# A change to a kernel

A Trainium2 kernel in raw Bass. Each change is traced through the code before it is run; then its result is given, and at the end why.

## The inputs

From the reference program:

~~~python
D_MODEL = 1024
BATCH = 1
SEQ = 256
DEPTH = 2
GRID_W = 64
CTX_LEN = 256
N_MIXERS = 4
Q_BLOCK = 128
CHUNK = 64
ROPE_THETA = 10000.0
NORM_EPS = 1e-6
N_MOD = 9
D_FF = 2816
DIFF_HEADS = 8
DIFF_HEAD_DIM = D_MODEL // DIFF_HEADS // 2
RET_HEADS = 4
RET_KEY_DIM = D_MODEL // RET_HEADS
RET_VAL_DIM = 2 * D_MODEL // RET_HEADS
HGRN_EXPAND = 128
HGRN_HEADS = D_MODEL // HGRN_EXPAND
HGRN_KEY_DIM = HGRN_EXPAND
HGRN_VAL_DIM = D_MODEL // HGRN_HEADS
GQA_HEAD_DIM = 128
GQA_Q_HEADS = D_MODEL // GQA_HEAD_DIM
GQA_KV_HEADS = 2
GQA_GROUP = GQA_Q_HEADS // GQA_KV_HEADS
kernel_name = "hybrid_interleaved_diffusion_trunk"
_drawn_inputs = setup_inputs
def setup_inputs(seed: int = 0) -> dict:
    key = jax.random.key(seed)
    ks = jax.random.split(key, 32)
    D, F = D_MODEL, D_FF
    cnt = [len(range(m, DEPTH, N_MIXERS)) for m in range(N_MIXERS)]
    nA, nB, nC, nD = cnt
    def nrm(i, shape, scale):
        return jax.random.normal(ks[i], shape, jnp.float32) * scale
    gqa_in = D + 2 * GQA_KV_HEADS * GQA_HEAD_DIM
    return {
        "x": nrm(0, (BATCH, SEQ, D), 1.0),
        "c": nrm(1, (BATCH, D), 1.0),
        "ctx": nrm(2, (BATCH, CTX_LEN, D), 1.0),
        "c_ctx": nrm(3, (D,), 1.0),
        "mod_w": nrm(4, (DEPTH, D, N_MOD * D), 0.5 * D ** -0.5),
        "mod_b": nrm(5, (DEPTH, N_MOD * D), 0.02),
        "ffn1_w13": nrm(6, (DEPTH, D, 2 * F), D ** -0.5),
        "ffn1_w2": nrm(7, (DEPTH, F, D), F ** -0.5),
        "ffn2_w13": nrm(8, (DEPTH, D, 2 * F), D ** -0.5),
        "ffn2_w2": nrm(9, (DEPTH, F, D), F ** -0.5),
        "diff_w_in": nrm(10, (nA, D, 3 * D), D ** -0.5),
        "diff_w_out": nrm(11, (nA, D, D), D ** -0.5),
        "diff_lambda": nrm(12, (nA, 4, DIFF_HEAD_DIM), 0.1),
        "diff_subln_g": 1.0 + nrm(13, (nA, 2 * DIFF_HEAD_DIM), 0.02),
        "ret_w_in": nrm(14, (nB, D, 6 * D), D ** -0.5),
        "ret_w_out": nrm(15, (nB, 2 * D, D), (2 * D) ** -0.5),
        "ret_decay_exp": 5.0 + jnp.arange(RET_HEADS, dtype=jnp.float32) + nrm(16, (nB, 2, RET_HEADS), 0.1),
        "hgrn_w_in": nrm(17, (nC, D, 5 * D), D ** -0.5),
        "hgrn_w_out": nrm(18, (nC, D, D), D ** -0.5),
        "hgrn_lb_logits": nrm(19, (DEPTH, D), 0.1),
        "hgrn_norm_g": 1.0 + nrm(20, (nC, HGRN_VAL_DIM), 0.02),
        "gqa_w_in": nrm(21, (nD, D, gqa_in), D ** -0.5),
        "gqa_w_out": nrm(22, (nD, D, D), D ** -0.5),
        "gqa_q_norm_g": 1.0 + nrm(23, (nD, GQA_HEAD_DIM), 0.02),
        "gqa_k_norm_g": 1.0 + nrm(24, (nD, GQA_HEAD_DIM), 0.02),
        "final_norm_g": 1.0 + nrm(25, (D,), 0.02),
    }
def setup_inputs(seed=0):
    import zlib
    import numpy as np
    out = dict(_drawn_inputs(seed))
    spreads = {}
    factors = {'diff_lambda': 3.766, 'diff_subln_g': 8.0, 'final_norm_g': 2.808}
    for name, (base, spread) in spreads.items():
        noise = np.random.default_rng([zlib.crc32(name.encode()), seed]).standard_normal(out[name].shape)
        drawn = base * np.exp(spread * noise) if base else spread * noise
        out[name] = __import__('jax').numpy.asarray(drawn.astype(out[name].dtype))
    for name, factor in factors.items():
        out[name] = (out[name] * factor).astype(out[name].dtype)
    return out
~~~

## The kernel

This version passes the check below. Parts that the changes do not touch are left out, as marked.

~~~python
from contextlib import ExitStack
import concourse.bass as bass
from concourse import mybir
import numpy as np
ALU = mybir.AluOpType
ACT = mybir.ActivationFunctionType
AX = mybir.AxisListType
F32 = mybir.dt.float32
F32R = mybir.dt.float32r
P = 128
D = 1024
DT = D // P
LAT = 256
CTX = 256
TOK = LAT + CTX
TT = TOK // P
F = 2816
FT = F // P
DEPTH = 2
N_MOD = 9
MODT = N_MOD * DT
# ... lines 22 to 25 left out
CW = 256
W2_ROWS = (6, 5, 6, 5)
UP_PAIRS = F // CW
# ... lines 29 to 34 left out
V_STEPS = 4 * (DH - 1) + AT_HI + 1
RH = 4
RK = 256
# ... lines 38 to 45 stand in the diff
G_STEPS = 18
def rope_rows(n_tokens, head_dim):
    nq = head_dim // 4
    t = np.arange(n_tokens, dtype=np.float32)
    row, col = np.floor(t / GRID_W).astype(np.float32), np.mod(t, GRID_W).astype(np.float32)
# ... lines 51 to 73 left out
def plan():
    phases = []
    at = dict(q=0, sa=0, sb=0, n=0, x=0, u=0, xh=0, nm=0, st=0, sq=0, fold=0, half=0, xp=0, unit=START_UNITS)
    def add(kind, q=0, s=0, sa=0, sb=0, n=0, x=0, u=0, **kw):
        phases.append(dict(kind=kind, **at, **kw))
        at["unit"] += kw.get("units", 0)
        made = {}
        if kind == "norm":
            parts = kw["T"] // LAT
            made = (dict(x=DT, xh=2 * DT, nm=DT, st=1, sq=DT) if at["n"] == 0 else
# ... lines 84 to 114 left out
    for before, ph in zip(phases, phases[1:]):
        ph["before"] = before
    return phases
def flat(t):
    return t.rearrange("p a b -> p (a b)")
# ... lines 120 to 125 left out
def trunk(nc, tokens, columns, cond_rows, row_params, mod_start, mod_rows, f1_w13, f1_w2, f2_w13, f2_w2,
# ... lines 127 to 131 left out
    with ExitStack() as stack:
        def sb(name, shape, dt=F32, where=stack):
            return where.enter_context(nc.sbuf_tensor(name, shape, dt))
        def sem(name):
            return stack.enter_context(nc.semaphore(name))
# ... lines 137 to 139 left out
        raw = sb("raw", [P, 4, PIECE])
        cond_row = raw[:, 2:4, :]
        wh = sb("wh", [P, 2, 8, CW], F32R)
        wl = sb("wl", [P, 2, 8, CW], F32R)
# ... lines 144 to 146 left out
        modT = sb("modT", [P, DEPTH * MODT, 2])
        cols_in = sb("cols_in", [P, COLUMNS])
        modb = cols_in[:, 0:DEPTH * MODT]
# ... lines 150 to 152 left out
        sc1 = sb("sc1", [P, DT, 2])
# ... lines 154 to 162 left out
        with ExitStack() as g:
            uh = sb("uh", [P, FT, TOK], F32R, where=g)
            ul = sb("ul", [P, FT, TOK], F32R, where=g)
# ... lines 166 to 171 stand in the diff
            a = taken[0] if at is None else at
            n = int(np.prod(shape))
            taken[0] = a + n
            assert taken[0] <= 2 * FT * TOK
            names = "abcd"[:len(shape)]
            flat = region[:, a:a + n]
            if len(shape) == 1:
                return flat
            return flat.rearrange(f"p ({' '.join(names)}) -> p {' '.join(names)}",
                                  **{k: v for k, v in zip(names[1:], shape[1:])})
        rows_in = part(4 * DD + 2 * RH, at=0)
# ... lines 183 to 195 stand in the diff
        ex_even = part(2, 2, TOK)
        aTd = part(2, TT, LAT)
        orawd = part(DH, TOK)
        droped = part(2, LAT)
        qr = part(DT, LAT, at=0)
        kr = part(DT, TOK)
        vr = part(TT, 2 * D)
        dec = part(2, TT, LAT)
        aTr = part(2, TT, LAT)
        orawr = part(2 * D // P, LAT)
        rroped = part(2, 2, LAT, at=taken[0] - 4 * LAT)
# ... lines 207 to 214 left out
        top, shift, mass, ratio = cols(4), cols(4), cols(16), cols(4)
# ... lines 216 to 219 left out
        unit_raw = cols(8).rearrange("p (u t j) -> p u t j", u=2, t=2)
        pt = stack.enter_context(nc.psum_tensor("pt", [P, 8, TOK], F32))
        SUM, BC = 7, 6
        raw_landed = [sem(f"raw_landed{n}") for n in range(4)]
        hi_ready = sem("hi_ready")
        lo_ready = sem("lo_ready")
# ... lines 226 to 240 left out
        unit_ready = sem("unit_ready")
        start_landed = [sem(f"start_landed{d}") for d in range(DT)]
# ... lines 243 to 249 stand in the diff
        lam_step, lam_exp = sem("lam_step"), sem("lam_exp")
        rope_landed, swapped, rope_terms, roped = (sem("rope_landed"), sem("swapped"), sem("rope_terms"),
# ... lines 252 to 294 left out
            return (ex_even, ex_odd)[u % 2][:, b]
        def masses(u, b):
# ... lines 297 to 307 stand in the diff
            if not late:
                return 2 * pair + s - 1
            return pair - late_pair + 1 + (2 * late_pair - 2 if s == 0 else 0)
# ... lines 311 to 314 left out
        def _(sp):
            def load(late, n, s, w, j, k0=0, rows=DT, relaxed=True):
                for p, part_rows in enumerate(halves_of(rows)):
                    a = k0 + p * halves_of(rows)[0]
                    if isinstance(n, int) and n == 2:
                        sp.wait_ge(lo_ready, p + 1)
                    else:
                        sp.wait_ge(lo_ready, 2 * n + p - (3 if late and relaxed else 1))
                    slot = raw_slot(late, s, p)
                    sp.dma_start(raw[:, slot, 0:part_rows * CW], column(w, j, a, part_rows)).then_inc(raw_landed[slot], 16)
            def column(w, j, k0, rows):
# ... lines 326 to 336 stand in the diff
                    sp.dma_start(where, column(w13[1][0], s * UP_PAIRS, p * DT // 2, DT // 2)).then_inc(start_piece_landed[2 * p + s], 16)
            sp.dma_start(cond_one, cond_rows[0:1, :]).then_inc(cond_landed, 16)
            sp.dma_start(cols_in[:], columns).then_inc(cols_landed, 16)
            for g in range(4):
                sp.dma_start(hT[:, 2 * g:2 * g + 2, :], tokens[:, 2 * g:2 * g + 2, :]).then_inc(x_landed[g], 16)
            start_load(0)
            sp.dma_start(keep[:], consts[:, 0:C_KEEP]).then_inc(keep_landed, 16)
            start_pieces(0)
            for d in range(1, DT):
                if d == DT - 1:
                    sp.wait_ge(cond_spread, 1)
# ... lines 348 to 350 left out
                if d == 5:
                    sp.dma_start(rows_in, row_params.partition_broadcast(P)).then_inc(rows_landed, 16)
            for ph in phases:
                kind, q0, late = ph["kind"], ph["q"], is_late(ph)
# ... lines 355 to 367 left out
                elif kind in ("diff_qk", "diff_v", "ret_q", "ret_k", "ret_v", "ret_gate"):
# ... lines 369 to 371 left out
                    if kind == "ret_q":
                        sp.wait_ge(unit_step, UNIT_STEPS * (UNITS - START_UNITS))
                    if kind == "diff_v":
                        sp.wait_ge(x_even, ph["xp"])
                        sp.dma_start(droped, consts[:, C_DROPE:C_RROPE].rearrange("p (a t) -> p a t", a=2)).then_inc(rope_landed, 16)
                    if kind == "ret_v":
                        sp.wait_ge(x_even, ph["xp"])
                        sp.dma_start(rroped, consts[:, C_RROPE:C_ALL].rearrange("p (a b t) -> p a b t", a=2, b=2)).then_inc(rope_landed, 16)
# ... lines 380 to 386 left out
                elif kind == "final":
                    for d in range(DT):
                        sp.wait_ge(y_done, d + 1)
                        sp.dma_start(out[:, d, :], ylast[:, d]).then_inc(stored, 16)
                    sp.wait_ge(stored, 16 * DT)
        @block.gpsimd
        def _(pool):
# ... lines 394 to 407 left out
            for ph in phases:
# ... lines 409 to 417 left out
                if ph.get("units"):
# ... lines 419 to 427 left out
                    if u0 == START_UNITS:
                        pool.wait_ge(lo_ready, 4)
                    if u0 == START_UNITS:
                        pool.wait_ge(lo_ready, 4)
# ... lines 432 to 454 left out
        def _(act):
            def split_chunk(ph, m, pieces=(0, 1)):
                chunk = 2 * ph["q"] + m
                split(chunk // 2, chunk % 2, rows=chunk_rows(ph, m), late=chunk >= 2 * late_pair, pieces=pieces)
            def split(pair, s, rows=DT, late=False, pieces=(0, 1)):
                act.wait_ge(chunk_done, 2 * pair + s - 1)
                for p in pieces:
                    part_rows, k0 = halves_of(rows)[p], p * halves_of(rows)[0]
                    slot = raw_slot(late, s, p)
                    act.wait_ge(raw_landed[slot], 16 * raw_count(late, pair, s))
                    nc.scalar.copy(flat(wh[:, s, k0:k0 + part_rows]), raw[:, slot, 0:part_rows * CW]).then_inc(hi_ready, 1)
# ... lines 466 to 478 left out
            def copy_out(ph, dst, T, i, s):
                for t in range(2):
                    tile_done((ph["sa"], ph["sb"])[s] + i, s, t, 2 * (ph["q"] + i) + s)
                    nc.scalar.copy(row(dst, 4 * i + 2 * s + t)[:, 0:T], pt[:, 2 * s + t, 0:T]).then_inc(evac[s], 1)
                split(ph["q"] + i + 1, s, late=is_late(ph))
            def decay_logs():
                act.wait_ge(g_step, 1)
                y = hvar[:, 0:2 * RH]
                nc.scalar.activation(y, lgam, ACT.Exp, scale=-float(np.log(2.0))).then_inc(g_act, 1)
# ... lines 488 to 490 left out
            def decay_exps(h):
# ... lines 492 to 495 left out
                for k in range(2):
                    nc.scalar.activation(dec[:, h % 2, 2 + k], gap, ACT.Exp, scale=lgam[:, h:h + 1],
                                         bias=bias_f[:, 2 * h + k:2 * h + k + 1]).then_inc(dec_exp, 1)
                    nc.scalar.activation(tmp[:, 2 + h % 2, k * LAT:(k + 1) * LAT], gap, ACT.Exp,
                                         scale=nlgam[:, RH + h:RH + h + 1],
                                         bias=bias_b[:, 2 * h + k:2 * h + k + 1]).then_inc(dec_exp, 1)
            def start_pieces(p):
                for s in range(2):
                    cut = slice(p * DT // 2, (p + 1) * DT // 2)
                    act.wait_ge(start_piece_landed[2 * p + s], 16)
                    nc.scalar.copy(flat(wh[:, s, cut]), modw_slot[:, s] if p else raw[:, s, :]).then_inc(hi_ready, 1)
            act.wait_ge(cols_landed, 16)
            nc.scalar.activation(cond[:].rearrange("p k j -> p (k j)"), cond_in, ACT.Silu).then_inc(cond_ready, 1)
# ... lines 509 to 512 left out
            nc.scalar.activation(flat(cond_row), flat(pt[:, 0:4, :]), ACT.Silu).then_inc(cond_row_ready, 1)
            start_pieces(0)
            for n_ph, ph in enumerate(phases):
                kind, q0, s0, T = ph["kind"], ph["q"], (ph["sa"], ph["sb"]), ph.get("T")
                late = is_late(ph)
                if kind == "norm":
# ... lines 519 to 525 stand in the diff
                                nc.scalar.activation(xh[:, k, cut], start_sq[k][:, cut], ACT.Identity, bias=modT[:, k, b:b + 1],
                                                     scale=sc1[:, k, b:b + 1]).then_inc(x_hi_done, 1)
                            if k >= 4:
                                act.wait_ge(x_ready, k - 3)
                            for b in range(2):
                                cut = slice(b * LAT, (b + 1) * LAT)
                                nc.scalar.activation(tmp[:, k % 4, cut], start_sq[k][:, cut], ACT.Identity, bias=modT[:, k, b:b + 1],
# ... lines 533 to 538 stand in the diff
                        cut = slice(half * LAT, (half + 1) * LAT)
                        act.wait_ge(normed, ph["nm"] + half * DT + k + 1)
                        nc.scalar.activation(xh[:, k, cut], tmp[:, k % 4, cut], ACT.Identity,
                                             bias=modT[:, m0 + k, half:half + 1]).then_inc(x_hi_done, 1)
# ... lines 543 to 561 left out
                                copy_out(after, qr, LAT, 0, 1)
                elif kind == "up":
                    def pair(i):
# ... lines 565 to 571 stand in the diff
                        split(q0 + i + 1, 1, late=late)
                    pair(0)
                    with act.Fori(1, UP_PAIRS) as i:
                        pair(i)
                elif kind == "down":
                    nc_, n = len(ph["rows"]), ph["n"]
                    for m in range(4 * nc_):
                        j, e = divmod(m, nc_)
                        if e == nc_ - 1 and not (ph["split"] and j == 3):
# ... lines 581 to 611 left out
                elif kind == "diff_attn":
                    def exps(u, b):
                        nk = TOK if u % 2 == 0 else CTX
# ... lines 615 to 628 left out
                    def square_o(h):
# ... lines 630 to 633 left out
                        nc.scalar.copy(orawd[:, h, :], pt[:, 5 + h % 2, :]).then_inc(o_copied, 1)
                    def hi_o(h):
                        act.wait_ge(o_scaled, h + 1)
                        nc.scalar.copy(xh[:, h, :], tmp[:, 2 + h % 2, :]).then_inc(o_hi, 1)
# ... lines 638 to 659 left out
                elif kind == "ret_gate":
                    def gate_pair(i):
                        for s in range(2):
# ... lines 663 to 666 left out
                            for t in range(2):
                                act.wait_ge(gated, 4 * i + 2 * s + t + 1)
                                nc.scalar.copy(row(oh, 4 * i + 2 * s + t), tmp[:, 2 + t, 0:LAT]).then_inc(gate_hi, 1)
# ... lines 670 to 674 left out
        def _(dve):
            def rest_chunk(ph, m, pieces=(0, 1)):
                chunk = 2 * ph["q"] + m
                rest(chunk, chunk % 2, rows=chunk_rows(ph, m), late=chunk >= 2 * late_pair, pieces=pieces)
            def rest(chunk, s, rows=DT, late=False, pieces=(0, 1)):
                for p in pieces:
                    part_rows, k0 = halves_of(rows)[p], p * halves_of(rows)[0]
                    cut = slice(k0, k0 + part_rows)
                    dve.wait_ge(hi_ready, 2 * chunk + p + 1)
                    nc.vector.tensor_tensor(flat(wl[:, s, cut]), raw[:, raw_slot(late, s, p), 0:part_rows * CW],
                                            flat(wh[:, s, cut].bitcast(F32)), ALU.subtract).then_inc(lo_ready, 1)
            def start_pieces(p):
                for s in range(2):
                    cut = slice(p * DT // 2, (p + 1) * DT // 2)
                    dve.wait_ge(hi_ready, 2 * p + s + 1)
                    nc.vector.tensor_tensor(flat(wl[:, s, cut]), modw_slot[:, s] if p else raw[:, s, :],
                                            flat(wh[:, s, cut].bitcast(F32)), ALU.subtract).then_inc(lo_ready, 1)
            def column_sum(dst, weights, j, products):
                return nc.vector.tensor_tensor_reduce(products[j], weights, cond_row[:, j, :], 1.0, 0.0, ALU.mult, ALU.add, dst)
# ... lines 694 to 698 left out
            def late_unit(u, odd):
                for t in range(2):
                    dve.wait_ge(mod_landed[t], 16 * (u - START_UNITS + 1))
                    for j in range(2):
                        if t or not (isinstance(u, int) and u == START_UNITS):
                            dve.wait_ge(unit_step, UNIT_STEPS * (u - START_UNITS) + 2 * t + j - 1)
                        column_sum(unit_raw[:, odd, t, j:j + 1], modw_slot[:, t, :], j, junk).then_inc(unit_step, 1)
# ... lines 706 to 713 left out
            def norm_mean(at, blocks, bank):
                dve.wait_ge(sum_ready, at + 1)
                mean(var[:, blocks], pt[:, bank, 0:blocks.stop - blocks.start], D).then_inc(var_ready, 1)
# ... lines 717 to 746 left out
            def decay_logs():
                y = hvar[:, 0:2 * RH]
                step = [1]
                def link(ins, wait=True):
                    step[0] += 1
                    ins.then_inc(g_step, 1)
                    if wait:
                        dve.wait_ge(g_step, step[0])
# ... lines 755 to 757 left out
                link(nc.vector.tensor_tensor(left, left, y, ALU.subtract), wait=False)
# ... lines 759 to 780 left out
            def decay_products(h):
                dve.wait_ge(dec_exp, 5 * h + 1)
                nc.vector.tensor_tensor(dec[:, h % 2, 0:2], dec[:, h % 2, 0:2], twice, ALU.mult).then_inc(dec_done, 1)
# ... lines 784 to 809 stand in the diff
                    dve.wait_ge(start_folded, d - 1)
# ... lines 811 to 817 stand in the diff
                if kind == "final":
                    fold(ph, 0, 0, slice(0, LAT))
                    norm_mean(ph["st"], slice(0, LAT // P), 4)
# ... lines 821 to 824 left out
                elif kind == "norm" and ph["n"] == 0:
                    def start_tile(k):
                        nc.vector.tensor_tensor(start_sq[k], hT[:, k, :], pt[:, BC, :], ALU.mult).then_inc(normed, 1)
                    def start_lo(k):
# ... lines 829 to 846 stand in the diff
                    dve.wait_ge(rows_landed, 16)
                    nc.vector.tensor_tensor(lamp, lamr[:, 0:4:2, :], lamr[:, 1:4:2, :], ALU.mult).then_inc(lam_step, 1)
# ... lines 849 to 851 left out
                elif kind == "norm":
                    n, L, first = ph["n"], ph["L"], 3 * ph["sub"]
                    m0 = L * MODT + first * DT
# ... lines 855 to 861 left out
                    def x_lo(half, k):
                        cut = slice(half * LAT, (half + 1) * LAT)
                        dve.wait_ge(x_hi_done, ph["xh"] + half * DT + k + 1)
                        nc.vector.scalar_tensor_tensor(xl[:, k, cut], tmp[:, k % 4, cut], modT[:, m0 + k, half:half + 1],
                                                       xh[:, k, cut].bitcast(F32), ALU.add,
                                                       ALU.subtract).then_inc((x_even, x_odd)[k % 2], 1)
                    def half_mean(half):
                        norm_mean(ph["st"] + half, slice(half * LAT // P, (half + 1) * LAT // P), 4 + half)
                    dve.wait_ge(unit_ready, units_of(L, first + 1))
                    nc.vector.tensor_scalar(sc1[:], modT[:, m0 + DT:m0 + 2 * DT, :], 1.0, None, ALU.add).then_inc(sc_ready, 1)
# ... lines 872 to 896 left out
                    if T == TOK:
# ... lines 898 to 902 left out
                        for k in range(DT):
# ... lines 904 to 906 left out
                            if after["kind"] == "ret_q" and k == 3:
                                rest(2 * (after["q"] + 1) + 1, 1, late=is_late(after))
                    if units_of(L, first + 2) <= ph["unit"] - START_UNITS:
                        gate_columns(ph)
                elif kind == "up":
                    u0 = ph["unit"]
                    def pair(i, units, unit_first=False):
# ... lines 914 to 920 stand in the diff
                        if unit_first:
                            late_unit(u0, 0)
                        for t in range(2):
                            tile_done(s0[1] + i, 1, t, 2 * (q0 + i) + 1)
# ... lines 925 to 927 left out
                        for t in range(2):
                            dve.wait_ge(u_hi_done, ph["u"] + 2 * i + t + 1)
                            nc.vector.tensor_tensor(row(ul, 2 * i + t)[:, 0:T], tmp[:, 2 + t, 0:T],
                                                    row(uh, 2 * i + t)[:, 0:T].bitcast(F32), ALU.subtract).then_inc(u_ready, 1)
                        rest(2 * (q0 + i + 1) + 1, 1, late=late)
                    pair(0, False, unit_first=ph["units"] > 0)
                    beside = 1 + ph["units"] // 2
# ... lines 935 to 973 left out
                elif kind in ("diff_v", "ret_v"):
# ... lines 975 to 977 left out
                    if diff:
                        dve.wait_ge(lam_exp, 1)
                        nc.vector.tensor_tensor(neglam, lam_e[:, 1:2], lam_e[:, 0:1], ALU.subtract).then_inc(lam_step, 1)
# ... lines 981 to 990 left out
                    def rope(r, bank, tile, table):
                        cos, sin = table
                        dve.wait_ge(swapped, r + 1)
                        nc.vector.tensor_tensor(tmp[:, bank % 2, 0:LAT], pt[:, bank, 0:LAT], sin, ALU.mult).then_inc(rope_terms, 1)
                        nc.vector.tensor_tensor(tile, tile, cos, ALU.mult).then_inc(rope_terms, 1)
                        dve.wait_ge(rope_terms, 2 * r + 2)
                        nc.vector.tensor_tensor(tile, tile, tmp[:, bank % 2, 0:LAT], ALU.add).then_inc(roped, 1)
# ... lines 998 to 1014 left out
                elif kind == "diff_attn":
                    def row_max(u, b):
                        nk = TOK if u % 2 == 0 else CTX
# ... lines 1018 to 1022 left out
                    def mix(u, b):
                        nk = TOK if u % 2 == 0 else CTX
# ... lines 1025 to 1034 left out
                        nc.vector.scalar_tensor_tensor(e[:, 0, 0:nk], e[:, 1, 0:nk], ratio[:, b:b + 1],
                                                       e[:, 0, 0:nk], ALU.mult, ALU.add).then_inc(mixed, 1)
# ... lines 1037 to 1058 left out
                    def lo_o(h):
                        dve.wait_ge(o_hi, h + 1)
                        nc.vector.tensor_tensor(xl[:, h, :], tmp[:, 2 + h % 2, :], xh[:, h, :].bitcast(F32),
                                                ALU.subtract).then_inc(x_ready, 1)
# ... lines 1063 to 1072 left out
                elif kind == "ret_attn":
# ... lines 1074 to 1093 left out
                    mean(hvar[:, 0:2 * RH], pt[:, SUM, 0:2 * RH], RV).then_inc(rvar, 1)
# ... lines 1095 to 1100 left out
                elif kind == "ret_gate":
                    dve.wait_ge(rscaled, RH)
                    def gate_pair(i):
                        for s in range(2):
# ... lines 1105 to 1111 left out
                            for t in range(2):
                                tile = 4 * i + 2 * s + t
                                dve.wait_ge(gate_hi, tile + 1)
                                nc.vector.tensor_tensor(row(ol, tile), tmp[:, 2 + t, 0:LAT], row(oh, tile).bitcast(F32),
                                                        ALU.subtract).then_inc(x_ready, 1)
                    gate_pair(0)
                    with dve.Fori(1, 4) as i:
# ... lines 1119 to 1125 stand in the diff
                    bank = pt[:, 2 * out_set + t, 0:T]
                    if "hi" in parts:
                        if t == 0:
                            piece(chunk, k)
# ... lines 1130 to 1139 stand in the diff
                        one(0, k, ("hi",))
                        one(1, k, ("hi",))
                        by_row[1](k)
                        a = one(0, k, ("lo",))
                        b = one(1, k, ("lo",))
                    if stop:
                        a.then_inc(first_tile_done[out_set], 1)
                else:
                    for k in range(nk):
                        a = one(0, k, ("hi", "lo"))
                    if stop:
                        a.then_inc(first_tile_done[out_set], 1)
                    if between:
                        between()
                    for k in range(nk):
                        b = one(1, k, ("hi", "lo"))
                b.then_inc(chunk_done, 1)
            def claim(s, set_use, t):
                if not (isinstance(set_use, int) and set_use == 0):
                    pe.wait_ge(evac[s], 2 * set_use - 1 + t)
            def piece(chunk, k):
                for p, row0 in enumerate((0, halves_of(DT)[0])):
# ... lines 1162 to 1169 stand in the diff
                ins.then_inc(start_made, 1)
            def start_products(d):
                halves = TOK // LAT
                for s in range(2):
                    pe.wait_ge(lo_ready, 2 * (d // (DT // 2)) + s + 1)
                    if s == 0:
                        pe.wait_ge(x_hi_done, halves * (d + 1))
                    for t in range(2):
                        cut, bank = slice(t * P, (t + 1) * P), pt[:, 2 * s + t, :]
                        nc.tensor.matmul(bank, wh[:, s, d, cut], xh[:, d, :], start=(d == 0), stop=False)
                        nc.tensor.matmul(bank, wl[:, s, d, cut], xh[:, d, :], start=False, stop=False)
                pe.wait_ge(x_ready, d + 1)
                for s in range(2):
                    for t in range(2):
                        cut, bank = slice(t * P, (t + 1) * P), pt[:, 2 * s + t, :]
                        ins = nc.tensor.matmul(bank, wh[:, s, d, cut], xl[:, d, :], start=False, stop=(d == DT - 1))
                        if d == DT - 1:
                            ins.then_inc((first_tile_done[s], chunk_done)[t], 1)
            def x_tiles(T):
                return (lambda k: xh[:, k, 0:T]), (lambda k: xl[:, k, 0:T])
            def sum_r(h):
                pe.wait_ge(rsquared, h + 1)
                for b in range(2):
                    for e in range(4):
                        at = e * LAT + b * P
                        ins = nc.tensor.matmul(pt[:, SUM, 2 * h + b:2 * h + b + 1],
# ... lines 1196 to 1198 left out
            def spread_r():
                pe.wait_ge(rrstd, 1)
                pe.wait_ge(rcopied, RH)
                for h in range(RH):
                    for b in range(LAT // P):
                        column = hrstd[:, 2 * h + b:2 * h + b + 1]
# ... lines 1205 to 1215 stand in the diff
                    cut = slice(half * LAT, (half + 1) * LAT)
                    for s in range(2):
                        for k in range(DT):
# ... lines 1219 to 1221 left out
                            for t in range(2):
                                if half == 0 and k == 0:
                                    claim(s, (ph["sa"], ph["sb"])[s], t)
                                for w in (wh, wl):
# ... lines 1226 to 1262 left out
            pe.wait_ge(ones_ready, 1)
            pe.wait_ge(cond_landed, 16)
# ... lines 1265 to 1280 stand in the diff
                ins = nc.tensor.matmul(pt[:, BC, b * P:(b + 1) * P], rstd[:, b:b + 1].broadcast_to([P, P]), ident,
                                       start=True, stop=True)
# ... lines 1283 to 1289 stand in the diff
            for ph in phases:
                kind, q0, s0, T = ph["kind"], ph["q"], (ph["sa"], ph["sb"]), ph.get("T")
                if kind == "final" or kind == "norm" and T == LAT:
                    half_sums(ph, 0)
                    half_spread(ph, 0)
# ... lines 1295 to 1301 stand in the diff
                    if kind == "diff_qk":
                        first_pair(ph, (0, 1), True)
# ... lines 1304 to 1308 left out
                    if kind == "ret_gate":
                        linear_pair(ph, 0, T, [lambda: sum_r(RH - 1), spread_r])
                    with pe.Fori(0 if kind == "ret_k" else 1, count) as i:
# ... lines 1312 to 1314 left out
                elif kind in ("diff_v", "ret_v"):
                    diff = kind == "diff_v"
                    per, count, base = (4, 2, 0) if diff else (2, 4, 16)
                    def natural_pair(i, first):
                        for s in range(2):
                            pe.wait_ge(lo_ready, 2 * (2 * (q0 + i) + s + 1))
# ... lines 1321 to 1341 left out
                elif kind == "diff_attn":
                    def score(u, b):
                        h, g = u // 2, u % 2
                        nk, k0 = (TOK, 0) if g == 0 else (CTX, LAT)
# ... lines 1346 to 1430 left out
                elif kind == "down":
                    nc_, x0, u0 = len(ph["rows"]), ph["x"], ph["u"]
                    if ph["f"]:
                        hi, lo = (lambda k: uh[:, k, 0:T]), (lambda k: ul[:, k, 0:T])
                    elif ph["L"] == 0:
                        hi, lo = x_tiles(T)
                    else:
                        hi, lo = (lambda k: oh[:, k, :]), (lambda k: ol[:, k, :])
                    ready, upto = (u_ready, u0 - FT) if ph["f"] else (x_ready, x0 - sum(ph["rows"]))
                    for m in range((3 if ph["split"] else 4) * nc_):
                        j, e = divmod(m, nc_)
                        k0, rows_, g = first_row(ph, e), ph["rows"][e], j % 2
                        by_row = None
                        h_, l_ = (lambda k, k0=k0: hi(k0 + k)), (lambda k, k0=k0: lo(k0 + k))
                        if m == 0 and not ph["f"]:
                            by_row = (lambda k: pe.wait_ge(ready, upto + k + 1), lambda k: None)
# ... lines 1447 to 1449 left out
                    if ph["split"]:
# ... lines 1451 to 1455 left out
                        for i, (m, e, half) in enumerate(passes):
                            cut = slice(half * LAT, (half + 1) * LAT)
                            first, final = half not in halves[:i], half not in halves[i + 1:]
                            fresh = all(m != before for before, _, _ in passes[:i])
                            spent = all(m != after for after, _, _ in passes[i + 1:])
                            for t in range(2):
                                if first:
                                    claim(half, s0[half] + 2 - half, t)
                                bank = pt[:, 2 * half + t, 0:LAT]
# ... lines 1465 to 1482 left out
def chunked(w):
    *lead, k, n = w.shape
    w = w.reshape(*lead, k // P, P, n // CW, CW)
    return np.moveaxis(w, -2, -4).swapaxes(-2, -3).reshape(*lead, n // CW, P, k // P * CW)
def columns_of(v):
    return np.asarray(v).reshape(-1, P).T
def laid_out(inputs):
# ... lines 1490 to 1503 stand in the diff
        "diff_w_in": chunked(a["diff_w_in"][0]), "diff_w_out": chunked(a["diff_w_out"][0]),
        "ret_w_in": chunked(a["ret_w_in"][0]), "ret_w_out": chunked(a["ret_w_out"][0]),
# ... lines 1506 to 1520 left out
~~~

## The check

Each version is built for the chip and then run in the instruction-level simulator with its race detector on. The run must end, and the outputs must be finite and agree with the reference within bounds. A version can fail by a data race, a semaphore race, a deadlock, NaN or inf, wrong values, a read of memory that it has not written, or a refusal by the build. The simulator fills memory that was never written with NaN and refuses most reads of bytes that still belong to an earlier tile.

## Change 1, to the kernel above

~~~diff
--- before.py
+++ after.py
@@ -38,8 +38,9 @@
 RV = 512
 UNITS = DEPTH * MODT // 2
 START_UNITS = 2 * DT // 2
-START_PE_SCALES = 1
-START_PE_TILES = [("shift", d) for d in range(DT)] + [("scale", d) for d in range(START_PE_SCALES)]
+START_ROW_SHIFTS = ()
+START_ROWS = [(part, d) for d in range(DT) for part in ("scale", "shift") if part == "scale" or d in START_ROW_SHIFTS]
+START_MADE = [("shift", d) for d in range(DT) if d not in START_ROW_SHIFTS]
 UNIT_STEPS = 4
 PIECE = DT * CW // 2
 UP_UNITS = 2 * UP_PAIRS - 1
@@ -166,6 +167,7 @@
         with ExitStack() as g:
             oh = sb("oh", [P, 2 * D // P, LAT], F32R, where=g)
             ol = sb("ol", [P, 2 * D // P, LAT], F32R, where=g)
+        extra_hi, extra_lo = (flat(uh[:, a:a + 4, :]).rearrange("p (k c) -> p k c", c=CW) for a in (4, 8))
         region = sb("region", [P, 2 * FT * TOK])
         taken = [0]
         def part(*shape, at=None):
@@ -183,13 +185,13 @@
         lamr = rows_in[:, 0:4 * DD].rearrange("p (a d) -> p a d", a=4)
         decr = rows_in[:, 4 * DD:]
         lamp = part(2, DD)
-        start_w = {tile: (part(DT, P) if tile in START_PE_TILES else part(D))
+        start_w = {tile: (part(DT, P) if tile in START_MADE else part(D))
                    for d in range(DT) for tile in (("shift", d), ("scale", d))}
         start_sq = [part(TOK) for _ in range(DT)]
         start_end = taken[0] - DT * TOK
         cond_one = region[0:1, start_end - 2 * D:start_end]
         def start_junk(d):
-            a = start_end - 2 * (DT - d + 1) * D
+            a = start_end - 2 * (DT - d + 1) * D if d > 1 else start_end + 4 * TOK
             return region[:, a:a + D], region[:, a + D:a + 2 * D]
         qk = part(2 * DH, TOK, at=0)
         vd = part(TT, D)
@@ -243,7 +245,8 @@
         x_landed = [sem(f"x_landed{g}") for g in range(4)]
         start_piece_landed = [sem(f"start_piece_landed{n}") for n in range(4)]
         cond_spread, start_folded = sem("cond_spread"), sem("start_folded")
-        start_made, start_step, start_cols = sem("start_made"), sem("start_step"), sem("start_cols")
+        start_made, start_step, start_shifted = sem("start_made"), sem("start_step"), sem("start_shifted")
+        start_scaled = sem("start_scaled")
         keep_landed, cols_landed, rows_landed = sem("keep_landed"), sem("cols_landed"), sem("rows_landed")
         cond_landed, cond_ready, cond_row_ready = sem("cond_landed"), sem("cond_ready"), sem("cond_row_ready")
         ones_ready = sem("ones_ready")
@@ -297,11 +300,7 @@
             at = 8 * (u // 2 % 2) + 4 * (u % 2) + 2 * b
             return mass[:, at:at + 2]
         def start_out(tile):
-            return pt[:, (SUM, 4, 5)[start_made_order.index(tile) % 3], 0:2]
-        start_made_order = ([("shift", 0)] + [("scale", d) for d in range(START_PE_SCALES)]
-                            + [("shift", d) for d in range(1, DT)])
-        def start_read(tile):
-            return 2 * tile[1] + (1 if tile[0] == "scale" else 2)
+            return pt[:, (SUM, 4, 5)[START_MADE.index(tile) % 3], 0:2]
         def raw_slot(late, s, p):
             return 2 * s + p if late else p
         def raw_count(late, pair, s):
@@ -326,11 +325,11 @@
                 at = slice(k0 * CW, (k0 + rows) * CW)
                 return w[j, :, at] if isinstance(j, int) else w[bass.ds(j, 1), :, at].rearrange("j p k -> (j p) k")
             def start_load(d):
-                sp.dma_start(start_w["shift", d].rearrange("p k c -> p (k c)"), mod_start[d]).then_inc(start_landed[d], 16)
-                if d < START_PE_SCALES:
-                    sp.dma_start(start_w["scale", d].rearrange("p k c -> p (k c)"), mod_start[DT + d]).then_inc(start_landed[d], 16)
+                sp.dma_start(start_w["scale", d], mod_rows[0, DT + d]).then_inc(start_landed[d], 16)
+                if d in START_ROW_SHIFTS:
+                    sp.dma_start(start_w["shift", d], mod_rows[0, d]).then_inc(start_landed[d], 16)
                 else:
-                    sp.dma_start(start_w["scale", d], mod_rows[0, DT + d]).then_inc(start_landed[d], 16)
+                    sp.dma_start(flat(start_w["shift", d]), mod_start[d]).then_inc(start_landed[d], 16)
             def start_pieces(p):
                 for s in range(2):
                     where = modw_slot[:, s] if p else raw[:, s, :]
@@ -519,7 +518,8 @@
                     n, m0 = ph["n"], ph["L"] * MODT + 3 * ph["sub"] * DT
                     if n == 0:
                         for k in range(DT):
-                            act.wait_ge(start_cols, 2 * k + 2)
+                            act.wait_ge(start_scaled, k + 1)
+                            act.wait_ge(start_shifted, k + 1)
                             act.wait_ge(normed, k + 1)
                             for b in range(2):
                                 cut = slice(b * LAT, (b + 1) * LAT)
@@ -533,6 +533,10 @@
                                                      scale=sc1[:, k, b:b + 1]).then_inc(affine, 1)
                             if k == 3:
                                 start_pieces(1)
+                            if k == 5:
+                                for p in range(2):
+                                    act.wait_ge(raw_landed[p], 16 * raw_count(False, 1, 0))
+                                    nc.scalar.copy(flat(extra_hi[:, p * DT // 2:(p + 1) * DT // 2]), raw[:, p, :]).then_inc(hi_ready, 1)
                         continue
                     before, after = ph["before"], phases[n_ph + 1]
                     def half_tile(half, k):
@@ -565,7 +569,8 @@
                         for t in range(2):
                             tile_done(s0[0] + i, 0, t, 2 * (q0 + i))
                             nc.scalar.activation(tmp[:, t, 0:T], pt[:, t, 0:T], ACT.Silu).then_inc(evac[0], 1)
-                        split(q0 + i + 1, 0, late=late)
+                        if not (isinstance(i, int) and q0 == 0):
+                            split(q0 + i + 1, 0, late=late)
                         for t in range(2):
                             act.wait_ge(evac[1], 2 * (s0[1] + i) + t + 1)
                             nc.scalar.copy(row(uh, 2 * i + t)[:, 0:T], tmp[:, 2 + t, 0:T]).then_inc(u_hi_done, 1)
@@ -784,26 +789,28 @@
                 dve.wait_ge(dec_exp, 5 * h + 5)
                 nc.vector.tensor_tensor(dec[:, h % 2, 2:4], dec[:, h % 2, 2:4],
                                         tmp[:, 2 + h % 2, :].rearrange("p (k t) -> p k t", k=2), ALU.add).then_inc(dec_done, 1)
-            def start_products(d, j):
-                if d >= START_PE_SCALES:
-                    if j == 0:
-                        dve.wait_ge(start_landed[d], 32)
-                        dve.wait_ge(cond_row_ready, 1)
-                    if d > START_PE_SCALES:
-                        dve.wait_ge(start_step, 2 * (d - START_PE_SCALES) + j - 1)
-                    column_sum(unit_raw[:, d % 2, 0, j:j + 1], start_w["scale", d], j, start_junk(d)).then_inc(start_step, 1)
-            def start_columns(d):
-                if d < START_PE_SCALES:
-                    dve.wait_ge(start_made, start_made_order.index(("scale", d)) + 1)
-                    made = start_out(("scale", d))
+            def start_products(d):
+                dve.wait_ge(start_landed[d], 32)
+                dve.wait_ge(cond_row_ready, 1)
+                for e, which in enumerate(("scale", "shift")):
+                    if (which, d) not in START_ROWS:
+                        continue
+                    step = 2 * START_ROWS.index((which, d))
+                    for j in range(2):
+                        if step + j >= 2:
+                            dve.wait_ge(start_step, step + j - 1)
+                        column_sum(unit_raw[:, d % 2, e, j:j + 1], start_w[which, d], j, start_junk(d)).then_inc(start_step, 1)
+                dve.wait_ge(start_step, 2 * START_ROWS.index(("scale", d)) + 2)
+                nc.vector.tensor_scalar(sc1[:, d, :], unit_raw[:, d % 2, 0, :], modb[:, DT + d:DT + d + 1], 1.0, ALU.add,
+                                        ALU.add).then_inc(start_scaled, 1)
+            def start_shift(d):
+                if ("shift", d) in START_ROWS:
+                    dve.wait_ge(start_step, 2 * START_ROWS.index(("shift", d)) + 2)
+                    made = unit_raw[:, d % 2, 1, :]
                 else:
-                    dve.wait_ge(start_step, 2 * (d - START_PE_SCALES + 1))
-                    made = unit_raw[:, d % 2, 0, :]
-                nc.vector.tensor_scalar(sc1[:, d, :], made, modb[:, DT + d:DT + d + 1], 1.0, ALU.add,
-                                        ALU.add).then_inc(start_cols, 1)
-                dve.wait_ge(start_made, start_made_order.index(("shift", d)) + 1)
-                nc.vector.tensor_scalar(modT[:, d, :], start_out(("shift", d)), modb[:, d:d + 1], None,
-                                        ALU.add).then_inc(start_cols, 1)
+                    dve.wait_ge(start_made, START_MADE.index(("shift", d)) + 1)
+                    made = start_out(("shift", d))
+                nc.vector.tensor_scalar(modT[:, d, :], made, modb[:, d:d + 1], None, ALU.add).then_inc(start_shifted, 1)
             for d in range(1, DT):
                 dve.wait_ge(sq_ready, d + 1)
                 if d > 1:
@@ -811,7 +818,7 @@
                 nc.vector.tensor_tensor(start_sq[0], start_sq[0], start_sq[d], ALU.add).then_inc(start_folded, 1)
             dve.wait_ge(sum_ready, 1)
             mean(var, pt[:, BC, 0:TT], D).then_inc(var_ready, 1)
-            start_columns(0)
+            start_products(0)
             for n_ph, ph in enumerate(phases):
                 kind, q0, s0, T = ph["kind"], ph["q"], (ph["sa"], ph["sb"]), ph.get("T")
                 late = is_late(ph)
@@ -829,18 +836,26 @@
                         dve.wait_ge(affine, 2 * (k + 1))
                         nc.vector.tensor_tensor(xl[:, k, :], tmp[:, k % 4, :], xh[:, k, :].bitcast(F32),
                                                 ALU.subtract).then_inc(x_ready, 1)
+                    start_pieces(0)
+                    start_products(1)
                     dve.wait_ge(bcast_ready, 1)
                     start_tile(0)
-                    start_pieces(0)
+                    start_shift(0)
                     for k in range(1, 3):
                         start_tile(k)
                     for k in range(1, DT):
-                        start_products(k, 0)
+                        start_shift(k)
                         start_lo(k - 1)
-                        if k == 4:
+                        if k == 3:
                             start_pieces(1)
-                        start_products(k, 1)
-                        start_columns(k)
+                        if k == 6:
+                            for p in range(2):
+                                half = slice(p * DT // 2, (p + 1) * DT // 2)
+                                dve.wait_ge(hi_ready, 5 + p)
+                                nc.vector.tensor_tensor(flat(extra_lo[:, half]), raw[:, p, :], flat(extra_hi[:, half].bitcast(F32)),
+                                                        ALU.subtract).then_inc(lo_ready, 1)
+                        if k + 1 < DT:
+                            start_products(k + 1)
                         if k + 2 < DT:
                             start_tile(k + 2)
                     start_lo(DT - 1)
@@ -914,7 +929,8 @@
                         if units:
                             late_bias(u0 + 2 * i - 2, 0)
                             late_unit(u0 + 2 * i - 1, 1)
-                        rest(2 * (q0 + i + 1), 0, late=late)
+                        if not (isinstance(i, int) and q0 == 0):
+                            rest(2 * (q0 + i + 1), 0, late=late)
                         if units:
                             late_bias(u0 + 2 * i - 1, 1)
                             late_unit(u0 + 2 * i, 0)
@@ -1119,7 +1135,8 @@
                         gate_pair(i)
         @block.tensor
         def _(pe):
-            def products(chunk, s, out_set, use, nk, hi, lo, T, start, stop, between=None, by_row=None):
+            def products(chunk, s, out_set, use, nk, hi, lo, T, start, stop, between=None, by_row=None, weights=None):
+                w_hi, w_lo = weights or (wh[:, s], wl[:, s])
                 def one(t, k, parts):
                     a, b = start and k == 0, stop and k == nk - 1
                     cut = slice(t * P, (t + 1) * P)
@@ -1130,10 +1147,10 @@
                         if a:
                             claim(out_set, use, t)
                     if "hi" in parts:
-                        nc.tensor.matmul(bank, wh[:, s, k, cut], hi(k), start=a, stop=False)
-                        nc.tensor.matmul(bank, wl[:, s, k, cut], hi(k), start=False, stop=False)
+                        nc.tensor.matmul(bank, w_hi[:, k, cut], hi(k), start=a, stop=False)
+                        nc.tensor.matmul(bank, w_lo[:, k, cut], hi(k), start=False, stop=False)
                     if "lo" in parts:
-                        return nc.tensor.matmul(bank, wh[:, s, k, cut], lo(k), start=False, stop=b)
+                        return nc.tensor.matmul(bank, w_hi[:, k, cut], lo(k), start=False, stop=b)
                 if by_row:
                     for k in range(nk):
                         by_row[0](k)
@@ -1162,8 +1179,8 @@
                     if k == row0:
                         pe.wait_ge(lo_ready, 2 * chunk + p + 1)
             def start_tile(tile):
-                if start_made_order.index(tile) >= 3:
-                    pe.wait_ge(start_cols, start_read(start_made_order[start_made_order.index(tile) - 3]))
+                if START_MADE.index(tile) >= 3:
+                    pe.wait_ge(start_shifted, START_MADE[START_MADE.index(tile) - 3][1] + 1)
                 for k in range(DT):
                     ins = nc.tensor.matmul(start_out(tile), start_w[tile][:, k, :], cond[:, k, :],
                                            start=(k == 0), stop=(k == DT - 1))
@@ -1205,11 +1222,12 @@
                         ins = nc.tensor.matmul(pt[:, 4 + h, b * P:(b + 1) * P], column.broadcast_to([P, P]), ident,
                                                start=True, stop=True)
                 ins.then_inc(rbcast, 1)
-            def linear_pair(ph, i, T, beside=()):
+            def linear_pair(ph, i, T, beside=(), extra=False):
                 hi, lo = x_tiles(T)
                 for s in range(2):
                     products(2 * (ph["q"] + i) + s, s, s, (ph["sa"], ph["sb"])[s] + i, DT, hi, lo, T, True, True,
-                             beside[s] if s < len(beside) else None)
+                             beside[s] if s < len(beside) else None,
+                             weights=(extra_hi, extra_lo) if extra and s == 0 else None)
             def first_pair(ph, halves, second):
                 norm = ph["before"]
                 for half in halves:
@@ -1265,16 +1283,13 @@
             for n in range(4):
                 ins = nc.tensor.matmul(pt[:, n, :], ones[0:1, :], cond_one[:, n * TOK:(n + 1) * TOK], start=True, stop=True)
             ins.then_inc(cond_spread, 1)
-            pe.wait_ge(cond_ready, 1)
-            for d in range(START_PE_SCALES):
-                pe.wait_ge(start_landed[d], 32)
-                if d == 0:
-                    start_tile(("shift", 0))
-                start_tile(("scale", d))
             pe.wait_ge(start_folded, DT - 1)
             for b in range(TT):
                 ins = nc.tensor.matmul(pt[:, BC, b:b + 1], start_sq[0][:, b * P:(b + 1) * P], ones[:, 0:1], start=True, stop=True)
             ins.then_inc(sum_ready, 1)
+            pe.wait_ge(cond_ready, 1)
+            pe.wait_ge(start_landed[0], 32)
+            start_tile(("shift", 0))
             pe.wait_ge(keep_landed, 16)
             pe.wait_ge(rstd_ready, 1)
             for b in range(TT):
@@ -1283,7 +1298,7 @@
             ins.then_inc(bcast_ready, 1)
             pe.wait_ge(cond_row_ready, 1)
             for d in range(DT):
-                if d + 1 < DT:
+                if ("shift", d + 1) in START_MADE:
                     pe.wait_ge(start_landed[d + 1], 32)
                     start_tile(("shift", d + 1))
                 start_products(d)
@@ -1295,7 +1310,9 @@
                 elif kind == "up":
                     if q0:
                         first_pair(ph, range(T // LAT), T == TOK)
-                    with pe.Fori(1, UP_PAIRS) as i:
+                    else:
+                        linear_pair(ph, 1, T, extra=True)
+                    with pe.Fori(1 if q0 else 2, UP_PAIRS) as i:
                         linear_pair(ph, i, T)
                 elif kind in ("diff_qk", "ret_q", "ret_k", "ret_gate"):
                     count, T = {"diff_qk": (4, TOK), "ret_q": (2, LAT), "ret_k": (2, TOK), "ret_gate": (4, LAT)}[kind]
@@ -1490,14 +1507,14 @@
     a = {name: np.asarray(v) for name, v in inputs.items()}
     both = np.concatenate([a["x"][0], a["ctx"][0]])
     cond = np.stack([a["c"][0], a["c_ctx"]])
-    first = a["mod_w"][0][:, 0:2 * D].reshape(DT, P, 2 * DT, P)
+    first = a["mod_w"][0][:, 0:D].reshape(DT, P, DT, P)
     return {
         "tokens": both.T.reshape(DT, P, TOK).transpose(1, 0, 2),
         "columns": np.concatenate([columns_of(a["mod_b"]), columns_of(a["final_norm_g"]), columns_of(a["diff_subln_g"]),
                                    cond.reshape(2, DT, P).transpose(2, 1, 0).reshape(P, 2 * DT)], axis=1),
         "cond_rows": cond.reshape(1, 2 * D),
         "row_params": np.concatenate([a["diff_lambda"].reshape(-1), a["ret_decay_exp"].reshape(-1)]),
-        "mod_start": first.transpose(2, 1, 0, 3).reshape(2 * DT, P, D),
+        "mod_start": first.transpose(2, 1, 0, 3).reshape(DT, P, D),
         "mod_rows": a["mod_w"].transpose(0, 2, 1).reshape(DEPTH, MODT, P, D),
         "ffn1_w13": chunked(a["ffn1_w13"]), "ffn1_w2": chunked(a["ffn1_w2"]),
         "ffn2_w13": chunked(a["ffn2_w13"]), "ffn2_w2": chunked(a["ffn2_w2"]),
~~~

### Trace

1. Hunks in order.
 - Constants: `START_ROWS` (eight scales), `START_MADE` (eight shifts).
 - `extra_hi`, `extra_lo`: views of `uh` rows 4-7 and 8-11.
 - `start_w` tiles, and `start_junk` for d<=1 in `start_sq[4..7]`.
 - Semaphores `start_shifted`, `start_scaled` replace `start_cols`.
 - `start_out`: banks 7, 4, 5 by shift index.
 - SP `start_load`.
 - Act: norm waits, extra copies at k=5, skipped `split` in the first `up`.
 - DVE: `start_products`, `start_shift`, new start order, extra rest at k=6, skipped `rest`.
 - PE: `weights` in `products`, `start_tile` wait, `linear_pair(extra)`, start order, `Fori` from 2.
 - Host `mod_start` shrinks to DT tiles.

2. Host and loads. `first` is (k, p, d, c); `transpose(2, 1, 0, 3)` gives (d, p, k, c), reshaped (8, 128, 1024). `flat(start_w["shift", d])` is [128, 1024]. The scale load fills a [128, 1024] row tile. Each `start_landed[d]` gets two increments of 16, and every wait on it asks for 32. Sizes agree.

3. Junk for d=0 and 1. `start_end + 4 * TOK` begins `start_sq[4]`, and 2048 floats end exactly at `start_sq[7]`'s end. Are the squares still needed? The folds end at `start_folded` = 7, PE waits for that before `sum_ready`, and DVE waits `sum_ready` before `start_products(0)`. All reads are finished. The next writer is `start_tile(4)` at k=2, on DVE; `start_products(1)` already waited `start_step >= 4`. d=1 reuses d=0's junk: at step 2 the waits are 1 (j=0) and 2 (j=1), covering the same half each time.

4. Junk for d>=2 falls on `start_w` of d-1. For d=2 it overwrites shift 1 and scale 1. Has PE finished reading shift 1? `start_products(2)` is called at k=1 after `start_shift(1)`, which waits `start_made >= 2`. Scale 1 was read by `start_products(1)`, finished at `start_step` 4. For d=7, at k=6: `start_shift(6)` waits `start_made >= 7`, and scale 6 finished at `start_step` 14. The DMA into d-1 landed earlier, by the 32 wait. `cond_one` lies under tile 7, whose loads follow the printed `cond_spread` wait at d=7. This closes.

5. `unit_raw[:, d % 2, 0]`. Could d overwrite the sums before `sc1` for d-2 read them? The write waits `start_step >= 2d-1`, an increment of d-1's first column, issued on DVE after that read. DVE is strict FIFO, as the Trainium skill's tensor engine page states; its vector page also says a next op waits for the pipe unless otherwise noted, and warns that same-engine read-after-write still needs a semaphore. The read-after-write here has one: `2 * START_ROWS.index(("scale", d)) + 2`. The case of concern is write-after-read, with a whole later, completed instruction between.

6. `modb` before it lands? The removed path got its order through `cond_ready`. Now `start_products(0)` waits `cond_row_ready`; Act increments that after `act.wait_ge(cols_landed, 16)` earlier in its stream. Ordered.

7. Shift tiles on PE. Shift 0 goes to bank 7, shift 1 to 4, shift 2 to 5, shift 3 again to 7 after `start_shifted >= 1`; shift 7 goes to bank 4 after `start_shifted >= 5`, its last reader being shift 4. DVE reading d while PE writes d+1 or d+2 uses another bank. The mean uses bank 6, and the condition rows banks 0-3, left by `cond_row_ready`. No collision. At d=7 PE tests `("shift", 8)`, which is not in `START_MADE`, so it is skipped.

8. Is there a cycle in the start? DVE before the loop: sum, `start_products(0)`, `start_pieces(0)` (hi 1, 2), `start_products(1)`, then `bcast_ready`. Act's row Silu and `start_pieces(0)` precede its phases; the printed lines show no need for the broadcast there. PE's shift 0 needs `cond_ready` and landed loads. Lines 509 to 512 of Act are left out; `var_ready` is raised before DVE reaches the new wait.
 k=1: `start_shift(1)` needs PE's shift 1, issued before its products(0). `start_lo(0)` needs Act tile 0: scaled 1, shifted 1, normed 1, all present.
 k=3: scaled 4, shifted 4, normed 5, so Act completes tile 3 and then raises hi 3 and 4, which DVE's `start_pieces(1)` awaits.
 k=6: shift 6 needs PE past products(4), which needs `x_ready` 5 (made at k=5) and lo 4 (made at k=3). `start_lo(5)` needs Act tile 5, with scaled 6, shifted 6, normed 6, all present.
 k=7: shift 7 needs products(5), `x_ready` 6, made at k=6 before the extra wait. No cycle appears.

9. Extra chunk counts. Start pieces leave hi=4, lo=4. Act's k=5 copies make hi 5, 6; DVE waits `5 + p` and makes lo 5, 6. SP's n=2 load waits lo 1, 2, when raw slots 0, 1 are free, so it does not depend on chunk 0 finishing. Its call site is left out, but the printed SP start code ahead of the phases waits only on `cond_spread`. Act waits 16 * `raw_count(False, 1, 0)` = 16. The n=3 load waits `2 * 3 + p - 1` = 5, 6, exactly after the extra rest read each slot. Act's `split(1, 1)` waits 32 and makes hi 7, 8; `rest(3, 1)` waits 7, 8. The first `Fori` trip splits chunk 4: hi 9, 10, `raw_count` 3. Last trip i=10 prepares pair 11 in the old numbering. Skipping only pair 0 removes exactly the two increments moved earlier.

10. Could another call with an integer i skip a `rest`? Act prints `pair(0)` and a `Fori`. DVE prints `pair(0, ...)` and `beside = 1 + units // 2`; the remaining calls are left out, and nothing printed shows a second integer call.

11. PE. `linear_pair(ph, 1, T, extra=True)` does chunk 2 with extra weights (lo 5, 6 at k=0, 4) and chunk 3 with `wh[:, 1]`. `claim` with use 1 asks `evac >= 1 + t`. `Fori(2, 11)` continues; total chunks remain the same. Later, Act rewrites `wh[:, 0]` for chunk 4 after `chunk_done >= 3`, more than enough.

12. Lifetime of the extra weights in `uh`. Pair 0 writes rows 0, 1; pair 1 rows 2, 3; pair 2 rows 4, 5; pair 4 reaches row 8. Row 4 follows `evac[1]`, which follows chunk 5's tile. The Trainium skill's tensor engine page says matmuls complete in program order, so chunk 2 has finished reading. `oh` is opened in a second stack and belongs to later phases. Lines that place `modw_slot` and the late `junk` are left out.

13. Operand legality. 4 * 512 = 8 * 256, so the views are [128, 8, 256]; Act and DVE write F32R into 1024-element halves, and PE reads 128-column slices, like `wh`. The views reuse allocated bytes. `flat` inside `part` is local and does not hide the module function. `start_sq` junk is written before any read.

14. Weighing. Nothing printed fails. The riskiest new access is PE's chunk 2 read of weights kept in `uh`; it is filled under lo 5, 6 and protected by the `evac[1]` wait before row 4. What remains uncertain is in the left-out lines (other users of the retired names, the SP call site, DVE's later pairs). The forecast is a pass.

Verdict before the run: it passes the check (chance of passing: 85 in 100).

### Result

The version passed the check. It also gave the right result on a Trainium2 chip.

## Why change 1 passed

A near version failed with a data race:

~~~text
RaceCondition: Single-core race (core 0)
WRITE(region) without proper synchronization with prior op READ(region) which is PE instruction #9, but this WRITE is only synchronized with PE instructions through #8.
Prior Instruction I-5810 :  PE Matmult wait:S[start_landed0]>=32 out=[dt.float32@pt_set+3584:[[4096, 128], [1, 2]]] in=[dt.float32@cond_set:[[16, 128], [1, 2]], dt.float32@region_set+392:[[22528, 128], [1, 128]]] start_tensor_calc=True stop_tensor_calc=False tile_size=(128, 128) tile_position=(0, 0) 
[cut]
~~~

From that version to this one:

~~~diff
--- before.py
+++ after.py
@@ -192,5 +192,5 @@
         cond_one = region[0:1, start_end - 2 * D:start_end]
         def start_junk(d):
-            a = start_end - 2 * (DT - d + 1) * D if d else start_end + 4 * TOK
+            a = start_end - 2 * (DT - d + 1) * D if d > 1 else start_end + 4 * TOK
             return region[:, a:a + D], region[:, a + D:a + 2 * D]
         qk = part(2 * DH, TOK, at=0)
~~~

The place where it could most easily have broken is `start_junk(1)`. The code gives the offsets: `rows_in` takes 264 floats and `lamp` 128, so shift 0 of `start_w` begins at 392, and sixteen tiles of 1024 put `start_end` at 16776. With `if d else`, d=1 would get 16776 - 2*8*1024 = 392: its two products would land on shift 0 and scale 0.

DVE calls `start_products(1)` before `start_shift(0)`, the first wait on `start_made`. Its last printed completion from PE there is `sum_ready`: four matmuls for the condition rows plus four for the sums, PE #8. Shift 0's matmuls begin at #9. That matches the message: a read at `region_set+392`, with the write ordered only through #8. The part of the message shown does not name the writer; of the DVE writes printed before that wait, only the d=1, j=0 `column_sum` reaches offset 392.

With `if d > 1`, d=1 shares `start_sq[4]` to `start_sq[7]` with d=0. Their square-sum readers finished before `sum_ready`, and the `start_step` waits order the reuse. From d=2 on, `start_shift(d - 1)` waits `start_made` before the junk overwrites that shift. The rule, from the message, is that the write must be synchronised with the earlier read. No chip run of the near version is shown; the passing version has its own chip result.

The trace in hindsight. The forecast was right. Step 3 decided it: it placed d=0 and d=1 in `start_sq[4..7]` and closed both the old readers and the reuse. Step 4 closed d>=2 through `start_made`. Neither asked what d=1 would overwrite under the other formula, and step 14 ranked the extra weights as riskier; the near run puts the narrow margin at the junk. Steps 8, 9, 10 and 12 met left-out lines: Act's start, the SP call site, other `pair` calls, and `row` with the placement of `modw_slot` and `junk`. The pass shows no fault there in this version, without showing those lines.

To carry over. When a change moves a scratch-writing product earlier on one engine, recompute the scratch offset for each index and check that a wait before the write covers the other engine's last read of those bytes.
